# A change to a kernel

A Trainium2 kernel in raw Bass. Each change is traced through the code before it is run; then its result is given, and at the end why.

## The inputs

From the reference program:

~~~python
D_MODEL = 1024
BATCH = 1
SEQ = 512
DEPTH = 1
MEM_LEN = 256
CONV_W = 512
CONV_WIDTH = 3
ATT_HEADS = 8
ATT_DH = 64
ATT_W = ATT_HEADS * ATT_DH
MOBA_BLOCK = 256
MOBA_TOPK = 3
Q_CHUNK = 16
MEM_HEADS = 4
MEM_DH = 128
MEM_W = MEM_HEADS * MEM_DH
NUM_BUCKETS = 32
MAX_EXACT = NUM_BUCKETS // 2
MAX_DISTANCE = 1024
D_FF = 2816
FFN_CONV_WIDTH = 3
N_BRANCHES = 3
RMS_EPS = 1e-6
NEG = -1e30
IN_SPLITS = [CONV_W, CONV_W, CONV_W, ATT_W, ATT_W, ATT_W, MEM_W, D_MODEL, D_MODEL, D_MODEL]
IN_COLS = sum(IN_SPLITS)
IN_OFFSETS = list(np.cumsum(IN_SPLITS)[:-1])
HG_HEADS = 4
HG_DK = 128
HG_DV = 128
HG_WIDTH = HG_HEADS * HG_DV
SA_HEADS = 4
SA_DH = 64
SA_WIDTH = SA_HEADS * SA_DH
MEM_DH_2 = 64
MEM_WIDTH = MEM_HEADS * MEM_DH_2
MIX_WIDTH = HG_WIDTH + SA_WIDTH + MEM_WIDTH
IDX_HEADS = 8
IDX_DH = 64
TOPK_MAX = 256
N_MEM = 256
D_FF_2 = -(-8 * D_MODEL // (3 * 256)) * 256
CHUNK = 64
Q_BLOCK = 128
EPS = 1e-6
IN_WIDTH = sum(IN_SIZES)
f32 = jnp.float32
def setup_inputs(seed=0):
    out = dict(first_inputs(seed))
    for name, value in second_inputs(seed + 1).items():
        if name != "x":
            out[name + "_2"] = value
    return out
def setup_inputs(seed=0):
    import zlib
    import numpy as np
    out = dict(_drawn_inputs(seed))
    spreads = {}
    factors = {'g_mem': 7.573,
     'b_gate': 8.0,
     'ffn_conv_b': 5.857,
     'norm_mix_2': 6.531,
     'norm_mem_2': 41.967,
     'norm_ffn_2': 16.492,
     'hg_out_gain_2': 21.643,
     'sa_q_gain_2': 141.559,
     'sa_k_gain_2': 97.483,
     'mem_q_gain_2': 37.76,
     'mem_k_gain_2': 46.289}
    for name, (base, spread) in spreads.items():
        noise = np.random.default_rng([zlib.crc32(name.encode()), seed]).standard_normal(out[name].shape)
        drawn = base * np.exp(spread * noise) if base else spread * noise
        out[name] = __import__('jax').numpy.asarray(drawn.astype(out[name].dtype))
    for name, factor in factors.items():
        out[name] = (out[name] * factor).astype(out[name].dtype)
    return out
~~~

## The kernel

This version passes the check below. Parts that the changes do not touch are left out, as marked.

~~~python
import math
from contextlib import ExitStack
import numpy as np
import concourse.bass as bass
from concourse import mybir
F32 = mybir.dt.float32
F32R = mybir.dt.float32r
U8 = mybir.dt.uint8
ACT = mybir.ActivationFunctionType
ALU = mybir.AluOpType
AX = mybir.AxisListType
P = 128
D = 1024
KT = D // P
S = 512
TT = S // P
# ... lines 17 to 21 left out
FT = DFF // P
# ... lines 23 to 28 left out
TOPK = min(256, S // 4)
# ... lines 30 to 33 left out
VEC = {}
_at = 0
for _name, _n in [("g_pre_mix", 8), ("g_post_mix", 8), ("g_pre_ffn", 8), ("g_post_ffn", 8), ("g_mem", 8),
                  ("norm_mix_2", 8), ("norm_mem_2", 8), ("norm_ffn_2", 8), ("b_gate", 24),
                  ("conv_mix_w", 12), ("ffn_conv_w", 132), ("ffn_conv_b", 44),
                  ("sa_q_gain", 1), ("mem_q_gain", 1), ("sa_k_gain", 1), ("mem_k_gain", 1), ("hg_out_gain", 1)]:
    VEC[_name] = _at
    _at += _n
NVEC = _at
LOADS = [("mem_kv", 4), ("qm", 2), ("v", 2), ("q", 2), ("k", 2), ("cc", 2), ("cv", 2), ("cb", 2),
         ("branch", 18), ("w_out", 4), ("up", 22), ("down", 12), ("mem_kv_2", 2), ("iq", 2), ("idx", 1),
         ("hf", 2), ("hq", 2), ("sq", 1), ("sk", 1), ("mq", 1), ("sv", 1), ("hi", 2), ("hg", 2),
         ("w_out_2", 4), ("up_2", 22), ("down_2", 12)]
FIRST = {}
_at = 0
for _name, _n in LOADS:
    FIRST[_name] = _at
    _at += _n
NLOADS = _at
UNITS = ([("mem", h, i, M) for h in range(MHEADS) for i in range(TT)]
         + [("att", h, i, P * (i + 1)) for h in range(HEADS) for i in range(TT)]
         + [("mem_2", h, i, M) for h in range(SAH) for i in range(TT)]
         + [("sa", h, i, P * (i + 1)) for i in range(TT) for h in range(SAH)])
UNIT0 = {"mem": 0, "att": 16, "mem_2": 48, "sa": 64}
IDX = [(i, h) for i in range(1, TT) for h in range(IDXH)]
S_BANKS, S_BANKS_2, T_BANK, O_BANK, TAIL_BANK = (4, 5, 0, 1), (4, 5, 0), 6, 7, 1
MIX_MEM, MIX_HG, MIX_SA = 0, 256, 768
TAIL = 18
# ... lines 62 to 67 stand in the diff
LEVEL_ROUNDS = (0, 0, 2, 0, 1, 0, 1)
CONV_TILE = [(KT * t + KT - 1) // 3 + 1 for t in range(12)]
CONV_STEPS = CONV_TILE[1:10:2]
LOWS = [("mem", KT), ("x", KT), ("turn_mem", 4), ("turn_att", 4), ("conv", 4), ("merged", KT), ("ffn", KT),
        ("mem_2", KT), ("x_2", KT), ("turn_mix", KT), ("ffn_2", KT)]
LOW_END = {}
_at = 0
for _name, _n in LOWS:
    _at += _n
    LOW_END[_name] = _at
NORM_SUMS = {"mix": 8, "ffn": 16, "down": 32, "x_2": 40, "ffn_2": 52}
IW_SCALE = IDXH ** -0.5 * 64 ** -0.5
class Slot:
    def __init__(self, bank, before, ready, load, per=0, ready_per=0):
        self.bank, self.before, self.ready, self.load = bank, before, ready, load
        self.per, self.ready_per = per, ready_per
def plan_banks():
    used, told = [0] * 8, [0] * 8
    slot = {}
    def use(key, bank, load=None):
        if load is None:
            told[bank] += 1
        slot[key] = Slot(bank, used[bank], told[bank] if load is None else load + 1, load)
        used[bank] += 1
    def tiles(name, n, banks=(0, 1, 2, 3), first=None, per=1):
        for t in range(n):
            last = first is not None and t % per == per - 1
            use((name, t), banks[t % len(banks)], first + t // per if last else None)
    def together(name, first):
        for t in range(4):
            use((name, t), (4, 5, 2, 3)[t], {1: first, 3: first + 1}.get(t))
    def loop(name, banks, times, ends, loads):
        own = [b for c, b in enumerate(banks) if c not in ends]
        for c, b in enumerate(banks):
            if c in ends:
                slot[name, c] = Slot(b, used[b] + banks[:c].count(b), ends[c] + 1, ends[c], banks.count(b), loads)
            else:
# ... lines 105 to 111 left out
    def norm(k):
        use(("sum", k), 7)
# ... lines 114 to 141 left out
    norm("ffn")
# ... lines 143 to 147 left out
    norm("x_2")
# ... lines 149 to 156 left out
    for t in range(16):
        use((LEVEL_LOADS[t // 4], t % 4), t % 3, FIRST["sq"] + t // 4 if t % 4 == 3 else None)
# ... lines 159 to 178 left out
        self.engine, self.sem, self.n, self.add = engine, sem, 0, 0
# ... lines 180 to 189 left out
def build(nc, A, out):
    slot = plan_banks()
    ctx = ExitStack()
    with ctx:
# ... lines 194 to 204 left out
        square = [at(f"square{s}", (98 + 2 * s) * K, [S]) for s in range(2)]
# ... lines 206 to 211 left out
        ones = at("ones", small + 3328, [P])
# ... lines 213 to 285 left out
        th = [at(f"th{s}", AR + (24 + s) * K, [COLS]) for s in range(2)]
        mo_hi = at("mo_hi", AR + 16 * K, [KT, S], F32R)
        mo_lo = at("mo_lo", AR + 72 * K, [KT, S], F32R)
        aT = at("aT", 96 * K, [HG, TT * P])
        row_2 = [at(f"row_2{s}", AR + (72 + 2 * s) * K, [S]) for s in range(NLP)]
        pT_2 = [at(f"pT_2{s}", AR + (46 + 50 * s) * K, [TT, P]) for s in range(2)]
        assert base + AR + 98 * K <= nc.sbuf_usable_end, (base, AR, nc.sbuf_usable_end)
        bank = [ctx.enter_context(nc.psum_tensor(f"bank{b}", [P, 512], F32)) for b in range(8)]
        def sem(name):
            return ctx.enter_context(nc.semaphore(name))
        raw_full = [sem(f"raw_full{s}") for s in range(2)]
        hi_ready = sem("hi_ready")
        lo_ready = sem("lo_ready")
        w_used = sem("w_used")
        bank_ready = [sem(f"bank_ready{b}") for b in range(8)]
        bank_free = [sem(f"bank_free{b}") for b in range(8)]
        mem_in = [sem("mem_in0"), sem("mem_in1")]
        raw_half, hi_half, lo_half = sem("raw_half"), sem("hi_half"), sem("lo_half")
        mem_tok_in, x_tok_in, tok_sums, mean_ready = (sem(x_) for x_ in ("mem_tok_in", "x_tok_in", "tok_sums",
                                                                         "mean_ready"))
        x_in, vec_in, const_in, onehot_in = (sem(x_) for x_ in ("x_in", "vec_in", "const_in", "onehot_in"))
        mem2_in, mask_in = sem("mem2_in"), sem("mask_in")
        set_up = sem("set_up")
        act_step, dve_step = sem("act_step"), sem("dve_step")
        squared = sem("squared")
        summed = sem("summed")
        root_ready = sem("root_ready")
        diag_ready = sem("diag_ready")
        gated = sem("gated")
        conv_done = sem("conv_done")
        rounded = sem("rounded")
        split = sem("split")
        neg_max = sem("neg_max")
        exp_ready = sem("exp_ready")
        bias_saved = sem("bias_saved")
        toep_in = [sem("toep_in0"), sem("toep_in1")]
        merge_add = sem("merge_add")
        x_ready = sem("x_ready")
        seed = sem("seed")
        act_gate = sem("act_gate")
        prod = sem("prod")
        a_up = sem("a_up")
        a_down = sem("a_down")
        relu_used = sem("relu_used")
        heads_sq = sem("heads_sq")
        heads_ms = sem("heads_ms")
        heads_norm = sem("heads_norm")
        log_in, log_ready, log_used = sem("log_in"), sem("log_ready"), sem("log_used")
        hq_ready = sem("hq_ready")
        rms_col = sem("rms_col")
        up_ready, low_ready, z_ready, prefix_ready = sem("up_ready"), sem("low_ready"), sem("z_ready"), sem("prefix_ready")
        suffix_ready, kk_ready = sem("suffix_ready"), sem("kk_ready")
# ... lines 338 to 351 left out
        def B(key):
            return bank[slot[key].bank]
# ... lines 354 to 420 left out
        def _(pool):
            nc.gpsimd.memset(ones[:, :], 1.0).then_inc(set_up, 1)
# ... lines 423 to 437 left out
            pool.wait_ge(bank_free[slot["spread", "x_2"].bank], turn(("spread", "x_2")) + 1)
# ... lines 439 to 445 left out
            nc.gpsimd.memset(kmT[1][0:64, :, :], 0.0).then_inc(padded, 1)
            pool.wait_ge(padded, 6)
            pool.wait_ge(log_used, 1)
            nc.gpsimd.memset(skT[1][0:64, :, :], 0.0).then_inc(padded, 1)
            pool.wait_ge(padded, 7)
        @block.scalar
        def _(act):
            link = Chain(act, act_step)
            n = {"sq": 0, "heads": 0, "x": 0}
            def ready(key, i=None):
                act.wait_ge(*completion(key, i))
            def frees(key, ins):
                ins.then_inc(bank_free[slot[key].bank], 1)
            def round_w(m, i=None, per=0):
                if i is None:
                    if m >= NLOADS:
                        return
                    act.wait_ge(raw_full[m % 2], 16 * (m // 2 + 1))
                    if m >= 2:
                        act.wait_ge(w_used, m - 1)
                else:
                    act.wait_ge(raw_full[m % 2], 16 * (m // 2 + 1) + 8 * per * i)
                    act.wait_ge(w_used, m - 1 + per * i)
                nc.scalar.activation(w_hi[m % 2][:, :], raw[m % 2][:, :], ACT.Copy).then_inc(hi_ready, 1)
            def squares(src):
                if n["sq"] >= 2:
                    act.wait_ge(summed, n["sq"] - 1)
                nc.scalar.activation(square[n["sq"] % 2][:, 0:src.shape[-1]], src, ACT.Square).then_inc(squared, 1)
                n["sq"] += 1
            def root(width, sem_in, value):
                act.wait_ge(sem_in, value)
                nc.scalar.activation(st[:, 1, 0:width], st[:, 0, 0:width], ACT.Sqrt).then_inc(root_ready, 1)
            def norm_root(name, tokens):
                root(tokens // P, bank_free[7], turn(("sum", name)) + 1)
            def raised(hi, src, gain, j):
                nc.scalar.activation(hi, src, ACT.Copy, scale=vcol(gain, j)).then_inc(rounded, 1)
            def keep_rms(name, dst, tokens=S):
                ready(("spread", name))
                frees(("spread", name), nc.scalar.activation(dst[:, 0:tokens], B(("spread", name))[:, 0:tokens],
                                                             ACT.Copy))
            def tokens_out(name, dst, first=0, count=TT):
                for t in range(first, first + count):
                    ready((name, t))
                    frees((name, t), nc.scalar.activation(dst(t), B((name, t))[:, 0:COLS], ACT.Copy,
                                                          scale=st[:, 5, t % TT:t % TT + 1]))
            def turned(name, tiles, dst, scale=1.0):
                for j in tiles:
                    ready((name, j))
                    nc.scalar.activation(dst(j), B((name, j))[:, :], ACT.Copy, scale=scale).then_inc(rounded, 1)
            def attention(kind, count, between=None):
                rb, tb = (row, pT) if kind in ("mem", "att") else (row_2, pT_2)
                for s in range(count + LAG):
# ... lines 498 to 531 left out
            nc.scalar.activation(st[:, 4, 15:16], ones[:, 0:1], ACT.Sqrt)
# ... lines 533 to 612 left out
            for m in range(4):
                round_w(FIRST["w_out"] + m + 1)
                for j in (2 * m, 2 * m + 1):
                    ready(("w_out", j))
                    squares(B(("w_out", j))[:, :])
                    frees(("w_out", j), nc.scalar.activation(mixed[:, j, :], B(("w_out", j))[:, :], ACT.Copy))
            def next_input(gain, j):
# ... lines 620 to 622 left out
                squares(x[:, j, :])
# ... lines 624 to 628 left out
            norm_root("ffn", S)
            keep_rms("ffn", rms)
            def up_turn(name, i=None):
                it = 0 if i is None else i + 1
                for m in range(2):
                    if i is not None:
                        round_w(FIRST["up"] + m + 4, i, 2)
                    elif m:
# ... lines 637 to 659 left out
            for g in range(4):
                for m in range(3):
                    if 3 * g + m + 2 <= 12:
                        round_w(FIRST["down"] + 3 * g + m + 2)
                    if m:
                        j = 2 * g + m - 1
                        raised(mn2_hi[:, j, :], mem2T[:, j, :], "norm_mem_2", j)
                        squares(mem2T[:, j, :])
                for j in (2 * g, 2 * g + 1):
                    ready(("down", j % 4), j // 4)
                    squares(B(("down", j % 4))[:, :])
# ... lines 671 to 690 left out
            norm_root("x_2", S)
            keep_rms("x_2", rms)
# ... lines 693 to 746 left out
            for lv in range(LEVELS):
# ... lines 748 to 764 left out
                if lv in (0, 3, 5):
                    round_w(FIRST["sq"] + {0: 2, 3: 3, 5: 4}[lv])
# ... lines 767 to 780 left out
            def value_gate_tail(s):
                if s % 2 == 0 and 2 <= s <= 16:
                    if s == 2:
                        ready((("level", LEVELS - 1), 1))
                    tokens_out("hi", lambda t: v_hg[:, t % 4, t // 4 * COLS:(t // 4 + 1) * COLS], first=s // 2 - 1,
                               count=1)
                if s % 2 == 0 and 18 <= s <= 32:
                    t = s // 2 - 9
                    if t == 0:
                        act.wait_ge(half_rms, 1)
                    ready(("hg", t))
                    half_ = st[:, 5, 12 + t % TT:13 + t % TT]
                    nc.scalar.activation(g_tok[t // TT][:, t % TT, :],
                                         B(("hg", t))[:, 0:COLS], ACT.Copy, scale=half_)
                    if t >= 2:
                        act.wait_ge(gate_done, t - 1)
                    ins = nc.scalar.activation(th[t % 2][:, :], B(("hg", t))[:, 0:COLS], ACT.Tanh, scale=half_)
                    frees(("hg", t), ins)
                if s in (0, 8, 16, 24):
                    round_w(FIRST["hi"] + s // 8 + 1)
                if TAIL <= s < TAIL + 3:
                    c = s - TAIL
                    ready(("turn_kd", c))
                    frees(("turn_kd", c), nc.scalar.activation(kT[:, c, :, :], B(("turn_kd", c))[:, :]
                                                               .rearrange("p (h d) -> p h d", d=HDK), ACT.Copy))
                if TAIL + 6 <= s < TAIL + 10:
                    c = s - TAIL - 6
                    ready(("o_hg", c))
                    if c >= 2:
                        act.wait_ge(summed, n["sq"] - 1)
                    nc.scalar.activation(hg_sq[c % 2][:, :], B(("o_hg", c))[:, :], ACT.Square).then_inc(squared, 1)
                    n["sq"] += 1
                    frees(("o_hg", c), nc.scalar.activation(mix[:, c, MIX_HG:MIX_SA], B(("o_hg", c))[:, :], ACT.Copy))
                if s == NORM_HG:
                    head_root(HG * TT)
            attention("mem_2", 2 * SAH * TT, value_gate_tail)
            turned("turn_mix", range(2), lambda j: mo_hi[:, j, :])
            turned("turn_mix", range(2, 6), lambda j: mo_hi[:, j, :], vcol("hg_out_gain", 0))
            turned("turn_mix", range(6, KT), lambda j: mo_hi[:, j, :])
            for m in range(4):
                round_w(FIRST["w_out_2"] + m + 1)
                for j in (2 * m, 2 * m + 1):
                    wait_own(("w_out_2", j))
                    raised(h_hi[:, j, :], x[:, j, :], "norm_ffn_2", j)
                    squares(x[:, j, :])
            round_w(FIRST["up_2"] + 1)
            round_w(FIRST["up_2"] + 2)
            norm_root("ffn_2", S)
            keep_rms("ffn_2", rms)
            def up_2_turn(name, i=None):
                it = 0 if i is None else i + 1
                if i is not None:
                    round_w(FIRST["up_2"] + 4, i, 2)
                for c in range(2):
                    act.wait_ge(bank_free[slot[name, c].bank], turn((name, c), i) + 1)
                    nc.scalar.activation(y[c][:, :], y[c][:, :], ACT.Silu).then_inc(act_gate, 1)
# ... lines 837 to 850 left out
        def _(dve):
            link = Chain(dve, dve_step)
            n = {"sum": 0, "root": 0, "low": 0, "heads": 0}
            def ready(key, i=None):
                dve.wait_ge(*completion(key, i))
            def frees(key, ins):
                ins.then_inc(bank_free[slot[key].bank], 1)
            def wait_free(key, i=None):
                dve.wait_ge(bank_free[slot[key].bank], turn(key, i) + 1)
            def split_w(m, i=None, per=0):
                if i is None and m >= NLOADS:
                    return
                dve.wait_ge(hi_ready, m + 1 if i is None else m + 1 + per * i)
                nc.vector.tensor_tensor(w_lo[m % 2][:, :], raw[m % 2][:, :], w_hi[m % 2][:, :].bitcast(F32),
                                        ALU.subtract).then_inc(lo_ready, 1)
            def split_part(m, part):
                if part == 0:
                    dve.wait_ge(hi_ready, m + 1)
                cut = slice(part * SLOT // 2, (part + 1) * SLOT // 2)
                ins = nc.vector.tensor_tensor(w_lo[m % 2][:, cut], raw[m % 2][:, cut],
                                              w_hi[m % 2][:, cut].bitcast(F32), ALU.subtract)
                if part == 1:
                    ins.then_inc(lo_ready, 1)
            def add_squares(first, tokens=S, into=None):
                into = ssq if into is None else into
                src = square[n["sum"] % 2][:, 0:tokens]
                dve.wait_ge(squared, n["sum"] + 1)
                if first:
                    nc.vector.tensor_copy(into[:, 0:tokens], src).then_inc(summed, 1)
                else:
                    dve.wait_ge(summed, n["sum"])
                    nc.vector.tensor_tensor(into[:, 0:tokens], into[:, 0:tokens], src, ALU.add).then_inc(summed, 1)
                n["sum"] += 1
            def inverse_root(width):
                n["root"] += 1
                ms, r, t = st[:, 0, 0:width], st[:, 2, 0:width], st[:, 3, 0:width]
                dve.wait_ge(root_ready, n["root"])
                link(nc.vector.reciprocal(r, st[:, 1, 0:width]))
                link(nc.vector.tensor_tensor(t, r, r, ALU.mult))
                link(nc.vector.tensor_tensor(t, t, ms, ALU.mult))
                link(nc.vector.tensor_scalar(t, t, -0.5, 1.5, ALU.mult, ALU.add))
                link(nc.vector.tensor_tensor(r, r, t, ALU.mult))
            def norm_scale(name, tokens, keep=None, extra=0):
                width = (tokens + extra) // P
                ready(("sum", name))
                frees(("sum", name), nc.vector.tensor_scalar(st[:, 0, 0:width], B(("sum", name))[:, 0:width],
                                                             1.0 / D, EPS, ALU.mult, ALU.add))
                wait_free(("sum", name))
                inverse_root(width)
                if extra:
                    nc.vector.tensor_copy(st[:, 5, 10:12], st[:, 2, tokens // P:width]).then_inc(rms_col, 1)
                if keep is not None:
                    ins = nc.vector.tensor_copy(st[:, 5, keep:keep + tokens // P], st[:, 2, 0:tokens // P])
                    if name == "x_2":
                        link(ins)
                        ins = nc.vector.tensor_scalar(st[:, 5, 4:8], st[:, 5, 0:4], IW_SCALE, None, ALU.mult)
                    ins.then_inc(rms_col, 1)
                for c in range(tokens // P):
                    ins = nc.vector.tensor_scalar(diag[:, c, :], ident[:, :], st[:, 2, c:c + 1], None, ALU.mult)
                ins.then_inc(diag_ready, 1)
            def low_part(lo, src, hi, key=None):
                n["low"] += 1
                dve.wait_ge(rounded, n["low"])
                nc.vector.tensor_tensor(lo, src, hi.bitcast(F32), ALU.subtract).then_inc(split, 1)
                if key is not None:
                    dve.wait_ge(split, n["low"])
                    dve.sem_inc(bank_free[slot[key].bank], 1)
            def low_gained(lo, src, gain, hi, j):
                n["low"] += 1
# ... lines 920 to 925 stand in the diff
                for j in tiles:
                    ins = nc.vector.scalar_tensor_tensor(out=src(j), in0=src(j), scalar=vcol(gain, j), in1=spread,
                                                         op0=ALU.mult, op1=ALU.mult)
                    if j == KT - 1:
                        frees(("spread", name), ins)
                        wait_free(("spread", name))
                    else:
                        link(ins)
# ... lines 934 to 948 stand in the diff
                    for t in (2 * m, 2 * m + 1):
                        ready((name, t))
                        normal(name, t, dst(t), scale)
            def normal(name, t, dst, scale=None, i=None):
                src = B((name, t))[:, :]
                if scale is None:
                    ins = nc.vector.tensor_tensor(dst, src, rms[:, :], ALU.mult)
                else:
                    ins = nc.vector.scalar_tensor_tensor(out=dst, in0=src, scalar=scale, in1=rms[:, :],
                                                         op0=ALU.mult, op1=ALU.mult)
                frees((name, t), ins)
            def attention(kind, count, bias_of, dst, between=None):
                rb = row if kind in ("mem", "att") else row_2
                for s in range(count + LAG + 1):
                    if s < count:
                        w = UNIT0[kind] + s
                        _, h, i, keys = UNITS[w]
                        ready(("S", w))
                        S_ = B(("S", w))[:, 0:keys]
                        scale = -1.0
                        if kind == "mem_2":
                            scale = q_root[:, int(UNITS[w][0] == "mem_2"), 1, SAH * i + h:SAH * i + h + 1]
                        if UNITS[w][0] in ("mem", "mem_2"):
# ... lines 972 to 1057 left out
            def conv_branch(s):
# ... lines 1059 to 1074 left out
                elif part_ == 1:
# ... lines 1076 to 1113 left out
            for m in range(4):
                split_w(FIRST["w_out"] + m + 1)
                for j in (2 * m, 2 * m + 1):
                    add_squares(j == 0)
# ... lines 1118 to 1122 left out
            norm_scale("ffn", S)
            for c in range(2):
                nc.vector.memset(y[2 + c][:, :], 0.0).then_inc(a_down, 1)
            wait_free(("spread", "ffn"))
            def up_turn(name, i=None):
                it = 0 if i is None else i + 1
                for m in range(2):
                    if i is not None:
                        split_w(FIRST["up"] + m + 4, i, 2)
                    elif m:
# ... lines 1133 to 1136 left out
                    for c in (2 * m, 2 * m + 1):
                        wait_free((name, c), i)
                        dve.wait_ge(seed, 4 * it + (c + 1))
                        col = VEC["ffn_conv_w"] + c % 2 + (FT if m else 0)
                        link(nc.vector.scalar_tensor_tensor(
                            out=y[c][:, 1:], in0=tap[c % 2][:, 0:S - 1],
                            scalar=vec[:, bass.ds(2 * it + (col + 2 * FT), 1)], in1=y[c][:, 1:], op0=ALU.mult,
                            op1=ALU.add))
                        nc.vector.scalar_tensor_tensor(
                            out=y[c][:, 2:], in0=tap[c % 2][:, 0:S - 2], scalar=vec[:, bass.ds(2 * it + col, 1)],
# ... lines 1147 to 1162 left out
            for g in range(4):
                for m in range(3):
                    if 3 * g + m + 2 <= 12:
                        split_w(FIRST["down"] + 3 * g + m + 2)
                    if m:
                        j = 2 * g + m - 1
                        low_gained(mn2_lo[:, j, :], mem2T[:, j, :], "norm_mem_2", mn2_hi[:, j, :], j)
                        add_squares(j == 0, M, ssq_mem)
                for j in (2 * g, 2 * g + 1):
                    add_squares(j == 0)
# ... lines 1173 to 1185 left out
            norm_scale("x_2", S, keep=0)
            def head_norm(src, sq, tokens, keep=None):
# ... lines 1188 to 1191 left out
                link(nc.vector.tensor_reduce(st[:, 0, 0:width], heads(sq), AX.X, ALU.add))
# ... lines 1193 to 1201 left out
            wait_free(("spread", "x_2"))
# ... lines 1203 to 1228 left out
            def top_keys(first, last):
                for r in range(first, last):
                    i, step = 1 + r // (TOPK // 8), r % (TOPK // 8)
# ... lines 1232 to 1235 left out
                    if step == TOPK // 8 - 1:
# ... lines 1237 to 1282 left out
            for lv in range(LEVELS):
# ... lines 1284 to 1306 left out
                if lv in (1, 4, 6):
                    split_w(FIRST["sq"] + {1: 2, 4: 3, 6: 4}[lv])
                top_keys(20 + sum(LEVEL_ROUNDS[:lv]), 20 + sum(LEVEL_ROUNDS[:lv + 1]))
# ... lines 1310 to 1313 left out
            def value_gate_tail(s):
                if 1 <= s <= 28 - sum(LEVEL_ROUNDS):
                    top_keys(19 + sum(LEVEL_ROUNDS) + s, 20 + sum(LEVEL_ROUNDS) + s)
                for part_ in range(2):
                    if s - part_ in (0, 8, 16, 24):
                        split_part(FIRST["hi"] + (s - part_) // 8 + 1, part_)
                if TAIL + 3 <= s < TAIL + 6:
                    c = s - TAIL - 3
                    ready(("state", c))
                    if c == 0:
                        link(nc.vector.tensor_copy(state[:, 0, :, :], B(("state", 0))[:, :]
                                                   .rearrange("p (h d) -> p h d", d=HDK)))
                    else:
                        for h in range(HG):
                            ins = nc.vector.scalar_tensor_tensor(
                                out=state[:, c, h, :], in0=state[:, c - 1, h, :], scalar=e_last[:, h, c:c + 1],
                                in1=B(("state", c))[:, h * HDK:(h + 1) * HDK], op0=ALU.mult, op1=ALU.add)
                        link(ins)
                    dve.sem_inc(bank_free[slot["state", c].bank], 1)
                    dve.sem_inc(state_ready, 1)
                if TAIL + 6 <= s < TAIL + 10:
                    c = s - TAIL - 6
                    dve.wait_ge(squared, n["sum"] + 1)
                    nc.vector.tensor_reduce(st[:, 0, HG * c:HG * (c + 1)], hg_sq[c % 2][:, :]
                                            .rearrange("p (h d) -> p h d", d=HDK), AX.X, ALU.add).then_inc(summed, 1)
                    n["sum"] += 1
                if s == NORM_HG - 1:
                    dve.wait_ge(summed, n["sum"])
                    link(nc.vector.tensor_scalar(st[:, 0, :], st[:, 0, :], 1.0 / HDK, EPS, ALU.mult, ALU.add))
                    dve.sem_inc(heads_ms, 1)
                    n["heads"] += 1
                if s == NORM_HG:
                    inverse_root(HG * TT)
                if s % 2 == 0 and 18 <= s <= 32:
                    t = s // 2 - 9
                    wait_free(("hg", t))
                    g_ = g_tok[t // TT][:, t % TT, :]
                    nc.vector.scalar_tensor_tensor(out=g_, in0=th[t % 2][:, :], scalar=1.0, in1=g_, op0=ALU.add,
                                                   op1=ALU.mult).then_inc(gate_done, 1)
                if NORM_HG + 2 <= s < NORM_HG + 2 + TT:
                    c = s - NORM_HG - 2
                    dve.wait_ge(gate_done, TT + c + 1)
                    wait_free(("o_hg", c))
                    for h in range(HG):
                        o_ = mix[:, c, MIX_HG + h * HDK:MIX_HG + (h + 1) * HDK]
                        ins = nc.vector.scalar_tensor_tensor(
                            out=o_, in0=o_, scalar=st[:, 2, HG * c + h:HG * c + h + 1],
                            in1=g_tok[h // 2][:, c, h % 2 * HDK:(h % 2 + 1) * HDK], op0=ALU.mult, op1=ALU.mult)
                    ins.then_inc(hg_scaled, 1)
            attention("mem_2", 2 * SAH * TT, lambda h, i: sel[:, i, 0:P * (i + 1)] if i else causal[:, :],
                      lambda h, i, unit: mix[:, i, (MIX_MEM if unit == "mem_2" else MIX_SA) + h * 64:
                                             (MIX_MEM if unit == "mem_2" else MIX_SA) + (h + 1) * 64],
                      between=value_gate_tail)
            for j in range(KT):
# ... lines 1368 to 1373 left out
            for m in range(4):
# ... lines 1375 to 1379 left out
                for j in (2 * m, 2 * m + 1):
                    low_gained(h_lo[:, j, :], x[:, j, :], "norm_ffn_2", h_hi[:, j, :], j)
                    add_squares(j == 0)
# ... lines 1383 to 1422 left out
        def _(pe):
            n = {"diag": 0, "heads": 0}
            def claim(key, i=None):
                if slot[key].before or i is not None:
                    pe.wait_ge(bank_free[slot[key].bank], turn(key, i))
# ... lines 1428 to 1436 left out
                return (w_hi if hi else w_lo)[m % 2][:, :].rearrange("p (k c) -> p k c", k=ktiles)
            def feature_tile(o, m, c, ah, al, tokens=S, ktiles=KT, fresh=None, first=True, last=True, kk_=None):
                for kt in range(kk_ or ktiles):
                    if fresh is not None:
                        pe.wait_ge(split, fresh + kt + 1)
                    cs = slice(c * P, (c + 1) * P)
                    ins = product(o[:, 0:tokens], w(m, 1, ktiles)[:, kt, cs], w(m, 0, ktiles)[:, kt, cs], ah(kt),
                                  al(kt), first and kt == 0, last and kt == (kk_ or ktiles) - 1)
                return ins
            def token_tile(o, m, t, ah, al, lo=0, hi=COLS, fresh=None):
                ts = slice(t * P, (t + 1) * P)
                for kt in range(KT):
                    if fresh is not None:
                        pe.wait_ge(split, fresh + kt + 1)
                    ins = product(o, ah[:, kt, ts], al[:, kt, ts], w(m, 1)[:, kt, lo:hi], w(m, 0)[:, kt, lo:hi],
                                  kt == 0, kt == KT - 1)
                return ins
            H = (lambda kt: h_hi[:, kt, :], lambda kt: h_lo[:, kt, :])
            def feature_loads(name, loads, fresh=None, act=H):
                for m in range(loads):
                    weights(FIRST[name] + m)
                    for c in range(2):
                        t = 2 * m + c
# ... lines 1460 to 1472 stand in the diff
                claim(("spread", name))
                pe.wait_ge(diag_ready, n["diag"])
                done(("spread", name), nc.tensor.matmul(B(("spread", name))[:, 0:tokens], ones[:, :],
                                                        diag[:, 0:tokens // P, :].rearrange("p c t -> p (c t)"),
                                                        start=True, stop=True))
            def together(name, first, fresh, norm_name):
                lag = 3
                for step in range(KT + lag):
                    for load in range(2):
                        kt = step - lag * load
                        if not 0 <= kt < KT:
                            continue
                        if kt == 0:
                            weights(first + load)
                            claim((name, 2 * load))
                            claim((name, 2 * load + 1))
                        pe.wait_ge(split, fresh + kt + 1)
                        for c in range(2):
                            cs = slice(c * P, (c + 1) * P)
                            t = 2 * load + c
                            ins = product(B((name, t))[:, :], w(first + load, 1)[:, kt, cs],
                                          w(first + load, 0)[:, kt, cs], h_hi[:, kt, :], h_lo[:, kt, :], kt == 0,
# ... lines 1495 to 1500 stand in the diff
                rb, tb = (row, pT) if kind in ("mem", "att") else (row_2, pT_2)
                for s in range(count + LAG + 1):
                    if LAG <= s < count + LAG and UNITS[UNIT0[kind] + s - LAG][0] in ("mem", "mem_2"):
                        u_ = UNIT0[kind] + s - LAG
                        pe.wait_ge(exp_ready, u_ + 1)
                        pe.sem_inc(bank_free[slot["S", u_].bank], 1)
                    if s < count:
                        u_ = UNIT0[kind] + s
                        unit, h, i, keys = UNITS[u_]
                        claim(("S", u_))
                        q_, k_ = qk(h, i, keys) if kind != "mem_2" else qk(unit, h, i, keys)
                        done(("S", u_), nc.tensor.matmul(B(("S", u_))[:, 0:keys], q_, k_, start=True, stop=True))
                    if LAG <= s < count + LAG:
                        u_ = UNIT0[kind] + s - LAG
                        keys = UNITS[u_][3]
                        claim(("T", u_))
                        pe.wait_ge(exp_ready, u_ + 1)
                        for c in range(keys // P):
                            ins = nc.tensor.transpose(B(("T", u_))[:, c * P:(c + 1) * P],
                                                      rb[u_ % NLP][:, c * P:(c + 1) * P], ident[:, :])
                        done(("T", u_), ins)
                    if s >= LAG + 1:
                        u_ = UNIT0[kind] + s - LAG - 1
                        unit, h, i, keys = UNITS[u_]
                        claim(("O", u_))
# ... lines 1526 to 1533 left out
            def turns(name, count, src, blocks):
                for j in range(count):
                    claim((name, j))
# ... lines 1537 to 1542 left out
            for c in range(2):
                claim(("mem_k", c))
# ... lines 1545 to 1556 left out
            for c in range(2, 4):
                claim(("mem_k", c))
# ... lines 1559 to 1561 left out
            for m in range(2):
                weights(2 + m)
                for t in range(MT):
                    key = ("mem_v", 2 * m + t)
                    claim(key)
# ... lines 1567 to 1569 left out
            for m in range(2):
                weights(FIRST["qm"] + m)
                for c in range(2):
                    key = ("qm", 2 * m + c)
                    claim(key)
                    done(key, feature_tile(B(key), FIRST["qm"] + m, c, *H, fresh=LOW_END["mem"] if m + c == 0 else None))
# ... lines 1576 to 1578 left out
            for t in range(2):
                claim(("bias", t))
# ... lines 1581 to 1585 left out
            def value_steps(s):
                for p_ in range(4 * s, 4 * s + 4) if s < MHEADS * TT else ():
                    t, kt = divmod(p_, KT)
                    ld, key, ts = FIRST["v"] + t // TT, ("v", t), slice(t % TT * P, (t % TT + 1) * P)
                    if kt == 0:
                        weights(ld)
                        claim(key)
# ... lines 1593 to 1612 left out
            def conv_steps(s):
                for p_ in range(3 * s, 3 * s + 3) if s < HEADS * TT else ():
# ... lines 1615 to 1617 left out
                    if kt == 0:
                        weights(ld)
                        claim(key)
# ... lines 1621 to 1629 left out
            with pe.Fori(0, 3) as i:
                for half in range(2):
                    for m in range(3):
# ... lines 1633 to 1636 left out
                        for c in range(2 if m < 2 else 4):
                            key = ("branch", 8 * half + 2 * m + c)
                            claim(key, i)
# ... lines 1640 to 1646 left out
            for m in range(4):
                weights(FIRST["w_out"] + m)
                for c in range(2):
                    key = ("w_out", 2 * m + c)
                    claim(key)
                    done(key, feature_tile(B(key), FIRST["w_out"] + m, c, lambda kt: br_hi[:, kt, :],
                                           lambda kt: br_lo[:, kt, :],
                                           fresh=LOW_END["conv"] if m + c == 0 else None))
            norm_sum("mix", S)
            norm_spread("mix")
            together("up_first", FIRST["up"], LOW_END["merged"], "ffn")
            norm_spread("ffn")
            def up(name):
                with pe.Fori(0, FT // 2 - 1) as i:
                    for m in range(2):
                        weights(FIRST[name] + 2 + m, i, 2)
                        for c in range(2):
                            claim((name, 2 * m + c), i)
                            done((name, 2 * m + c), feature_tile(B((name, 2 * m + c)), FIRST[name] + m, c, *H))
            def down_(name, hidden):
                with pe.Fori(0, 2) as i:
                    for g in range(2):
                        for c in range(2):
                            claim((name, 2 * g + c), i)
# ... lines 1671 to 1687 left out
            for m in range(2):
                weights(FIRST["mem_kv_2"] + m)
                for t in range(MT):
                    key = ("mem_kv_2", 2 * m + t)
                    claim(key)
# ... lines 1693 to 1697 left out
            together("iq", FIRST["iq"], LOW_END["mem_2"], "x_2")
            norm_spread("x_2")
# ... lines 1700 to 1705 left out
            claim(("ik", 0))
            done(("ik", 0), feature_tile(B(("ik", 0)), ld, 0, *H))
            claim(("iwT", 0))
# ... lines 1709 to 1712 left out
            claim(("iw", 0))
# ... lines 1714 to 1721 left out
            for w_, (i, h) in enumerate(IDX):
                claim(("idx", w_))
# ... lines 1724 to 1727 left out
            def load_tokens(name, ld):
                weights(ld)
                for t in range(TT):
                    claim((name, t))
# ... lines 1732 to 1734 left out
            def level_products(first, last):
                for p_ in range(first, last):
                    t, kt = divmod(p_, KT)
                    ld, key, ts = FIRST["sq"] + t // 4, (LEVEL_LOADS[t // 4], t % 4), slice(t % TT * P, (t % TT + 1) * P)
                    if p_ in TURNS or p_ - 3 in TURNS:
# ... lines 1740 to 1744 left out
                        elif f == 0:
                            wait_all(name[5:], range(4))
                        src = tok[int(name == "turn_sk")]
                        claim((name, f))
# ... lines 1749 to 1752 left out
                    if kt == 0:
                        if t % 4 == 0:
                            weights(ld)
                        claim(key)
# ... lines 1757 to 1763 left out
            for h in range(HG):
                claim(("self", h))
# ... lines 1766 to 1769 left out
            for lv in range(LEVELS):
# ... lines 1771 to 1773 left out
                for h in range(HG):
                    key = (("level", lv), h // 2)
                    if h % 2 == 0:
                        claim(key)
                    for c in range(TT):
                        z_ = chunk(z[lv % 2], h, c)
                        upper = z_.rearrange("p (n two l) -> p n two l", two=2, l=half)[:, :, 1, :]
                        at_ = (h % 2 * TT + c) * P // 2
                        ins = nc.tensor.matmul(B(key)[:, at_:at_ + P // 2].rearrange("p (n l) -> p n l", l=half), z_,
# ... lines 1783 to 1786 left out
            def tail(k):
                if 0 <= k < 3:
                    c = k
                    claim(("turn_kd", c))
# ... lines 1791 to 1795 left out
                elif 3 <= k < 6:
                    c = k - 3
                    claim(("state", c))
# ... lines 1799 to 1803 left out
                elif 6 <= k < 10:
                    c = k - 6
                    claim(("o_hg", c))
# ... lines 1807 to 1815 left out
            def mix_turn(j):
                claim(("turn_mix", j))
# ... lines 1818 to 1821 left out
            def value_gate_tail(s):
                for p_ in range(4 * s, 4 * s + 4) if s < 2 * SAH * TT else ():
                    t, kt = divmod(p_, KT)
                    ld, key, ts = FIRST["hi"] + t // TT, (("hi", "hg")[t // 8], t % 8), slice(t % TT * P, (t % TT + 1) * P)
                    if kt == 0:
                        weights(ld)
                        claim(key)
# ... lines 1829 to 1850 left out
            feature_loads("w_out_2", 4, fresh=LOW_END["x_2"],
# ... lines 1852 to 1878 left out
def lay_out_weights(a):
# ... lines 1880 to 1893 left out
    hq, hf, hi, hg, sq, sk, sv, iq, ik, iw, mq = (w_in2[:, o[j]:o[j + 1]] for j in range(11))
    idx = packed(np.pad(np.concatenate([ik, ik, iw], 1), ((0, 0), (0, COLS - 136))))
    parts = [packed(a["w_mem_kv"][0]), qm, v, q, k, cc, cv, cb, *branches, packed(a["w_out"][0]),
             up(a["w_up"][0]), down(a["w_down"][0]), packed(a["w_mem_kv_2"][0]), packed(iq), idx, packed(hf),
             packed(hq), packed(sq), packed(sk), packed(mq), packed(sv), packed(hi), packed(hg),
             packed(mixed_rows(a["w_out_2"][0])), up(a["w_ffn_in_2"][0]), down(a["w_ffn_out_2"][0])]
    return np.ascontiguousarray(np.concatenate(parts, 0))
def columns(a):
    col = lambda x: x.reshape(-1, P).T
# ... lines 1903 to 1906 left out
    heads.append(col(a["hg_out_gain_2"]))
    return np.ascontiguousarray(np.concatenate([col(a[x]) for x in names] + heads, 1))
# ... lines 1909 to 1934 left out
~~~

## The check

Each version is built for the chip and then run in the instruction-level simulator with its race detector on. The run must end, and the outputs must be finite and agree with the reference within bounds. A version can fail by a data race, a semaphore race, a deadlock, NaN or inf, wrong values, a read of memory that it has not written, or a refusal by the build. The simulator fills memory that was never written with NaN and refuses most reads of bytes that still belong to an earlier tile.

## Change 1, to the kernel above

~~~diff
--- before.py
+++ after.py
@@ -62,6 +62,7 @@
 NORM_HG = TAIL + 10
 NLP = 4
 LAG = 3
+EARLY_SUMS = 3
 LEVEL_LOADS = ("sq", "sk", "mq", "sv")
 LEVEL_PRODUCTS = (32, 46, 60, 74, 88, 102, 115, 128)
 TURNS = {60: "turn_sq", 92: "turn_sk", 122: "turn_mq"}
@@ -920,6 +921,11 @@
                 dve.wait_ge(rounded, n["low"])
                 nc.vector.scalar_tensor_tensor(out=lo, in0=src, scalar=vcol(gain, j), in1=hi.bitcast(F32),
                                                op0=ALU.mult, op1=ALU.subtract).then_inc(split, 1)
+            def later_squares(j):
+                if j < EARLY_SUMS:
+                    n["sum"] += 1
+                else:
+                    add_squares(j == EARLY_SUMS)
             def residual(name, src, gain, next_gain, tiles, between=None):
                 spread = B(("spread", name))[:, :]
                 ready(("spread", name))
@@ -934,15 +940,15 @@
                     nc.vector.tensor_tensor(x[:, j, :], x[:, j, :], src(j), ALU.add).then_inc(x_ready, 1)
                     if j > 1:
                         low_gained(h_lo[:, j - 1, :], x[:, j - 1, :], next_gain, h_hi[:, j - 1, :], j - 1)
-                        add_squares(False)
+                        later_squares(j - 1)
                     if j == 0:
                         low_gained(h_lo[:, j, :], x[:, j, :], next_gain, h_hi[:, j, :], j)
-                        add_squares(True)
+                        later_squares(j)
                     if between is not None:
                         between(j)
                 if j == KT - 1:
                     low_gained(h_lo[:, j, :], x[:, j, :], next_gain, h_hi[:, j, :], j)
-                    add_squares(False)
+                    later_squares(j)
             def times_rms(name, loads, dst, scale=None):
                 for m in range(loads):
                     split_w(FIRST[name] + m + 1)
@@ -1460,13 +1466,24 @@
                         claim((name, t))
                         ins = feature_tile(B((name, t)), FIRST[name] + m, c, *act, fresh=fresh if t == 0 else None)
                         done((name, t), ins)
+            def early_sum(name, j):
+                if j == 0:
+                    claim(("sum", name))
+                at_ = NORM_SUMS[name] - KT + j
+                pe.wait_ge(squared, at_ + 1)
+                for c in range(TT):
+                    ins = nc.tensor.matmul(B(("sum", name))[:, c:c + 1], square[at_ % 2][:, c * P:(c + 1) * P],
+                                           ones[:, 0:1], start=j + c == 0, stop=False)
+                ins.then_inc(summed, 1)
             def norm_sum(name, tokens, *sources):
-                claim(("sum", name))
+                fresh = name not in ("ffn", "x_2")
+                if fresh:
+                    claim(("sum", name))
                 pe.wait_ge(summed, NORM_SUMS[name])
                 columns_ = [src[:, c * P:(c + 1) * P] for src, count in sources or ((ssq, tokens),)
                             for c in range(count // P)]
                 for c, col in enumerate(columns_):
-                    ins = nc.tensor.matmul(B(("sum", name))[:, c:c + 1], col, ones[:, 0:1], start=True, stop=True)
+                    ins = nc.tensor.matmul(B(("sum", name))[:, c:c + 1], col, ones[:, 0:1], start=fresh, stop=True)
                 done(("sum", name), ins)
             def norm_spread(name, tokens=S):
                 n["diag"] += 1
@@ -1495,6 +1512,8 @@
                                           kt == KT - 1)
                             if kt == KT - 1:
                                 done((name, t), ins)
+                    if step < EARLY_SUMS and norm_name in ("ffn", "x_2"):
+                        early_sum(norm_name, step)
                     if step == KT - 1:
                         norm_sum(norm_name, S)
             def attention(kind, count, qk, vv, between=None):
~~~

### Trace

1. Hunks in order.
 - Constant `EARLY_SUMS = 3`.
 - DVE `later_squares(j)`: for j < 3 it only advances `n["sum"]`; for j >= 3 it calls `add_squares(j == 3)`. Touches `square`, `ssq`, `squared`, `summed`.
 - `residual`: three `add_squares` calls become `later_squares(j - 1)`, `later_squares(j)`, `later_squares(j)`.
 - PE `early_sum(name, j)`: four one-column matmuls from `square[at_ % 2]` into the "sum" bank, with one `summed` increment. `norm_sum` does not claim or start for "ffn" and "x_2".
 - `together`: calls `early_sum` at steps 0, 1, 2.

2. Indices. `NORM_SUMS["ffn"]` is 16, so `at_` = 8, 9, 10 for j = 0, 1, 2, in slots 0, 1, 0. For "x_2" it is 40, so `at_` = 32, 33, 34, in slots 0, 1, 0. The mix norm takes squares 0 to 7, the ffn norm 8 to 15. After that come 8 memory and 8 down squares (to 32), then 8 for x_2 (to 40). The numbering agrees with `n["sq"]` on ACT, and with `n["sum"]` on DVE because skipped tiles are counted.

3. Do the accumulation flags give the right sum? `start=j + c == 0` is true only for j = 0, c = 0. That matmul clears the written bits of the whole bank and writes column 0. Columns 1, 2, 3 then find clear bits and overwrite; j = 1 and 2 add in all four columns. The Trainium skill (PSUM) states this clear, overwrite and add rule. `norm_sum` adds `ssq` with `start=fresh`, false here, after which `done` releases the bank. `ssq` begins as a copy of tile 3 and takes tiles 4 to 7. The total is all eight tiles, each once.

4. Is the bank claimed correctly? Bank 7 carries "sum". `claim(("sum", name))` moves from step 7 to step 0 of the same `together`, whose tiles use banks 4, 5, 2, 3. No printed use of bank 7 lies between the two places. DVE reads the bank only after `ready(("sum", name))`, and `done` comes after the last matmul. No collision.

5. Operands. `square` is an F32 SBUF tensor of 512 columns, so a slice `c * P:(c + 1) * P` is 128 by 128, and `ones[:, 0:1]` is F32 SBUF. This is the form in which `ssq` and `ones` were already used. PE waits `squared >= at_ + 1`, incremented by ACT only, so every square is written before its read. Legal and ordered.

6. Deadlock? PE at step 0 needs `split` for tile 0 and `squared >= 9`. DVE issues `low_gained` for tile 0 needing of PE, in the printed lines, only work that PE issues before `together`, and ACT square 8 needs `summed >= 7`, already met. Square 10 needs `summed >= 9`, given by `early_sum(0)`; square 11 needs 10, given by `early_sum(1)`. PE at steps 1 and 2 needs only `split` and `squared` that then follow. No cycle.

7. `summed` now has two incrementing engines. ACT's guard is `act.wait_ge(summed, n["sq"] - 1)`, which protects the slot used two squares earlier. Starting from 8:
 - Square 10: waits 9. DVE's first increment needs `squared >= 12`, which is later, so only PE's j = 0 can meet it.
 - Square 11: waits 10. Only PE's j = 0 and j = 1 can meet it.
 - Square 12 (slot 0): waits 11. This should mean that `at_` = 10, read by PE at j = 2 from slot 0, has been consumed.

8. Can something else supply the 11th count? DVE runs `later_squares(3)`, hence `add_squares(True)`, with `n["sum"]` = 11. It executes `dve.wait_ge(squared, n["sum"] + 1)`, that is 12, then takes the `if first:` branch: `nc.vector.tensor_copy(into[:, 0:tokens], src).then_inc(summed, 1)`. The wait `dve.wait_ge(summed, n["sum"])` sits only in the `else` branch. Square 11 was released by `summed >= 10`, which says nothing of PE's j = 2 matmuls. DVE can therefore move `summed` from 10 to 11 while PE has not finished `early_sum` at step 2.

9. Does another path order PE's third sum before DVE's copy? DVE's `low_gained` waits on `rounded`, from ACT; its `link` waits are its own. Weight rounding for a further load needs `w_used`, and both loads in `together` run to kt = 7, so neither is finished at step 2. PE waits for DVE's `split`, which is the opposite direction. Parts of `next_input` and the `residual` calls are left out; no printed line supplies the order. Before step 2's sum PE also has that step's tile products to issue, so it can easily be behind.

10. Consequence. ACT's wait for 11 can be met by PE's j = 2 or by DVE's j = 3 increment. In the second case ACT overwrites `square[0]` with square 12 while PE may still read square 10 there. In the original all increments came from DVE in order. DVE's next add waits 12, which needs both increments, and `norm_sum` waits for 16, which needs all; those later waits are sound.

11. The x_2 pass repeats the pattern: the ambiguous value is 35, for square 36 over square 34. Its step is later than ffn's.

12. Weighing: arithmetic, claims and written bits hold. The fault is the unordered PE and DVE increments of `summed` at 11, where the first-tile branch skips its wait. The exposed overwrite of `square[0]` is its consequence. The forecast is a semaphore race in the ffn norm, with a reported data race on `square[0]` as the alternative form.

Verdict before the run: it fails with a semaphore race (chance of passing: 6 in 100).

### Result

The version failed with a semaphore race.

~~~text
SemaphoreRace: Activation (I-1008) waits for semaphore $140 summed >= 11, which can be met by PE (I-6885) (incremented it to 11) and also by DVE (I-2980) (incremented it to 12): on hardware the wait may pass after either.
~~~

## Trying a fix

Step 8 already finds it: PE (I-6885) raises `summed` to 11 in `early_sum`, while DVE (I-2980), the 12, is the first-tile copy that skips its wait. DVE must wait for `n["sum"]` there; waiting in `later_squares` leaves other norms alone and covers x_2.

~~~diff
--- before.py
+++ after.py
@@ -926,4 +926,6 @@
                     n["sum"] += 1
                 else:
+                    if j == EARLY_SUMS:
+                        dve.wait_ge(summed, n["sum"])
                     add_squares(j == EARLY_SUMS)
             def residual(name, src, gain, next_gain, tiles, between=None):
~~~

DVE's copy now waits for 11 in ffn and 35 in x_2, counts only PE can complete, so its increment is ordered after those ACT's wait counted. The new risk is a deadlock: PE's third sum needs splits of tiles 0 to 2, issued before this wait, and squares already released. PE reached 11 before DVE's 12 in the failed run. Left-out weight waits near x_2 are the remaining, likely small, risk. Chance of passing: 90 in 100.

The patched version stopped with an error in the simulator.

~~~text
RuntimeError: I-6963: start=False matmul into bank7 outside an open accumulation group in that PSUM bank (none started, already stopped, or the data belongs to another group): missing start=True?
~~~

### A second try, on top of the first

The `summed` race is gone and a fault it hid now shows. The message refuses I-6963, a `start=False` matmul into bank7 outside an open group. I-6885 was the third early sum, so I-6963 is very likely in the ffn `norm_sum`, at c = 1: only `early_sum` and the changed `norm_sum` printed above give bank7 such matmuls then. `early_sum` opens one group at j = 0, c = 0 and leaves it open. `norm_sum` then gives column 0 `start=False, stop=True`, which closes the bank's group, and column 1 comes with `start=False` after it. The change set this off by turning `start=True` into `start=fresh` beside an unchanged `stop=True`. Trace step 3 counted the starts and not the stops. A repair must stop only at the last column where the group is continued; fresh norms keep a stop per column.

~~~diff
--- before.py
+++ after.py
@@ -1486,5 +1486,6 @@
                             for c in range(count // P)]
                 for c, col in enumerate(columns_):
-                    ins = nc.tensor.matmul(B(("sum", name))[:, c:c + 1], col, ones[:, 0:1], start=fresh, stop=True)
+                    ins = nc.tensor.matmul(B(("sum", name))[:, c:c + 1], col, ones[:, 0:1], start=fresh,
+                                           stop=fresh or c == len(columns_) - 1)
                 done(("sum", name), ins)
             def norm_spread(name, tokens=S):
~~~

For ffn and x_2 the group now opens at the first early column, spans all sixteen one-column matmuls and closes at the fourth column of `norm_sum`, before `done` lets DVE read. Values do not change, since the stop flag alters no sum on the chip. The risk is a simulator that wants a stop on each column before its read, or a further fault later in the run, in x_2 or beyond. The early columns passed without starts of their own, which favours one group per bank. Chance of passing: 85 in 100.

The patched version passed the check.

The pass confirms that one DVE wait at tile 3 orders the increments of `summed` in both norms without a deadlock, and that one stop at the fourth column satisfies the group rule. That I-6963 was the c = 1 matmul rested on left-out numbering and is only supported. The wait's hunk never passed alone. The patch cures the fault and gives up DVE's copy overlapping PE's third sum; it was not run on a chip.

## Why change 1 failed

A wait for a count is safe from an increment it did not count when that increment is ordered after the wait, or after the increments that the wait counted. Here DVE's first increment was ordered after neither. Before the change every printed increment of `summed` came from DVE, in order, so a count named one consumer.

A chip could be harmed: the Trainium skill (architecture) says engines run in parallel and synchronise only through semaphores, so ACT could overwrite `square[0]` while PE reads it (not run).

The second fault is one of the check's group rule: a group that spans several columns of a bank stays open until its last matmul, and a stop before that leaves the next `start=False` without a group. Before the change each column started and stopped its own. The Trainium skill (PSUM) says the last-matmul flag has no observable effect on hardware, so there the early stop would not change the sums.

The trace in hindsight. Steps 7 and 8 decided the first fault and hold. Recounted, 8 + 3 + 1 = 12 supports step 10's remark that DVE's next add needs both increments. The first result confirms that no unseen line supplied the order step 9 looked for; that step, and parts of steps 4 and 6, leaned on left-out lines. The x_2 repeat in step 11, 35 for square 36, is not in the message; the patched version waits there too. Step 3's sum holds, but it did not weigh the unchanged `stop=True` beside `start=fresh`, which the second run refused. The pass of the patched version supports the start flags and the early claim of step 4, in the simulator.

To carry over. When part of a chain of buffer consumers moves to another engine but keeps the shared counting semaphore, check at each hand-over whether the new first consumer's increment is ordered after the last old one's, or after every wait that does not count it; if neither, a count no longer says which buffer was released. When the move also stretches one accumulation group over several columns, check the stop flags as well as the starts.
